# MoE expert blocks: matmul stationary operands widened from CAP (96) to 128 columns, with the spare columns zeroed on the Pool engine

A Trainium2 kernel in raw Bass, reviewed for correctness before it was run.

## The reference

~~~python
import jax, jax.numpy as jnp
from jax import lax
import numpy as np
D_MODEL = 1024
BATCH = 1
SEQ = 512
DEPTH = 1
PLE_DIM = 256
HEAD_DIM = 64
D_CONF = 3 * D_MODEL // 8
D_SHORT = 3 * D_MODEL // 8
D_POOL = D_MODEL - D_CONF - D_SHORT
D_IN = 2 * D_CONF + 3 * D_SHORT + D_POOL
IN_SPLITS = tuple(int(v) for v in np.cumsum([D_CONF, D_CONF, D_SHORT, D_SHORT, D_SHORT]))
CONF_KERNEL = 31
SHORT_KERNEL = 3
POOL_WINDOWS = (2, 4, 8, 16)
N_POOL_GROUPS = len(POOL_WINDOWS)
POOL_GROUP = D_POOL // N_POOL_GROUPS
N_EXPERTS = 32
TOP_K = 4
D_EXPERT = D_MODEL
SWIGLU_LIMIT = 7.0
SWIGLU_ALPHA = 1.702
MOE_BLOCK = 128
LN_EPS = 1e-5
DEEPNORM_ALPHA = float((2 * DEPTH) ** 0.25)
DEEPNORM_BETA = float((8 * DEPTH) ** -0.25)
def layer_norm(x, g, b):
    xf = x.astype(jnp.float32)
    mu = xf.mean(-1, keepdims=True)
    var = jnp.square(xf - mu).mean(-1, keepdims=True)
    y = (xf - mu) * lax.rsqrt(var + LN_EPS)
    return (y * g.astype(jnp.float32) + b.astype(jnp.float32)).astype(x.dtype)
def causal_depthwise_conv(u, w):
    k, c = w.shape
    return lax.conv_general_dilated(
        u, w[:, None, :].astype(u.dtype), window_strides=(1,), padding=[(k - 1, 0)],
        dimension_numbers=("NWC", "WIO", "NWC"), feature_group_count=c)
def multiscale_pool(v, pool_w, pool_scale):
    b, s, _ = v.shape
    vg = v.astype(jnp.float32).reshape(b, s, N_POOL_GROUPS, POOL_GROUP)
    cs = jnp.cumsum(vg, axis=1)
    means = []
    for g, w in enumerate(POOL_WINDOWS):
        c = cs[:, :, g]
        prev = jnp.pad(c[:, : s - w], ((0, 0), (w, 0), (0, 0)))
        cnt = jnp.minimum(jnp.arange(1, s + 1), w).astype(jnp.float32)[None, :, None]
        means.append((c - prev) / cnt)
    pooled = (jnp.stack(means, axis=2) - vg).astype(v.dtype)
    mixed = jnp.einsum("bsgc,gcd->bsgd", pooled, pool_w)
    return mixed.reshape(b, s, D_POOL) * pool_scale
def hybrid_mixer(x, w_in, conv_a_w, conv_a_b, ln_a_g, ln_a_b, conv_b_w, pool_w, pool_scale, w_out):
    z = x @ w_in
    a_val, a_gate, b_gate, c_gate, b_val, pool_in = jnp.split(z, IN_SPLITS, axis=-1)
    u = a_val * jax.nn.sigmoid(a_gate)
    u = causal_depthwise_conv(u, conv_a_w) + conv_a_b
    y_a = jax.nn.silu(layer_norm(u, ln_a_g, ln_a_b))
    y_b = b_gate * causal_depthwise_conv(c_gate * b_val, conv_b_w)
    y_c = multiscale_pool(pool_in, pool_w, pool_scale)
    return jnp.concatenate([y_a, y_b, y_c], axis=-1) @ w_out
def moe_ffn(h, router_w, router_b, w_gate_up, b_gate_up, w_down, b_down):
    bsz, s, d = h.shape
    n = bsz * s
    hf = h.reshape(n, d)
    logits = (hf @ router_w + router_b).astype(jnp.float32)
    top_logits, top_idx = lax.top_k(logits, TOP_K)
    gates = jax.nn.softmax(top_logits, axis=-1)
    e_flat = top_idx.reshape(-1)
    order = jnp.argsort(e_flat)
    e_sorted = e_flat[order]
    tok_sorted = order // TOP_K
    gate_sorted = gates.reshape(-1)[order].astype(h.dtype)
    counts = jnp.bincount(e_flat, length=N_EXPERTS)
    starts = jnp.cumsum(counts) - counts
    padded = (counts + MOE_BLOCK - 1) // MOE_BLOCK * MOE_BLOCK
    pad_ends = jnp.cumsum(padded)
    pad_starts = pad_ends - padded
    dest = pad_starts[e_sorted] + (jnp.arange(n * TOP_K) - starts[e_sorted])
    n_blocks = -(-(n * TOP_K) // MOE_BLOCK) + N_EXPERTS
    n_rows = n_blocks * MOE_BLOCK
    buf = jnp.zeros((n_rows, d), h.dtype).at[dest].set(hf[tok_sorted])
    block_start = jnp.arange(n_blocks) * MOE_BLOCK
    block_expert = jnp.minimum(jnp.searchsorted(pad_ends, block_start, side="right"), N_EXPERTS - 1)
    def expert_block(args):
        xb, e = args
        gu = xb @ w_gate_up[e] + b_gate_up[e]
        gate, up = jnp.split(gu, 2, axis=-1)
        gate = jnp.minimum(gate, SWIGLU_LIMIT)
        up = jnp.clip(up, -SWIGLU_LIMIT, SWIGLU_LIMIT)
        act = (up + 1.0) * gate * jax.nn.sigmoid(SWIGLU_ALPHA * gate)
        return act @ w_down[e] + b_down[e]
    yb = lax.map(expert_block, (buf.reshape(n_blocks, MOE_BLOCK, d), block_expert))
    y_sorted = yb.reshape(n_rows, d)[dest] * gate_sorted[:, None]
    out = jnp.zeros((n, d), h.dtype).at[tok_sorted].add(y_sorted)
    return out.reshape(bsz, s, d)
def first_inputs(seed: int = 0) -> dict:
    key = jax.random.key(seed)
    ks = jax.random.split(key, 23)
    f32 = jnp.float32
    nrm = lambda k, shape, scale: jax.random.normal(k, shape, f32) * scale
    L = DEPTH
    return {
        "x": nrm(ks[0], (BATCH, SEQ, D_MODEL), 1.0),
        "p": nrm(ks[1], (DEPTH, BATCH, SEQ, PLE_DIM), 1.0),
        "w_in": nrm(ks[2], (L, D_MODEL, D_IN), D_MODEL ** -0.5),
        "conv_a_w": nrm(ks[3], (L, CONF_KERNEL, D_CONF), CONF_KERNEL ** -0.5),
        "conv_a_b": nrm(ks[4], (L, D_CONF), 0.02),
        "ln_a_g": 1.0 + nrm(ks[5], (L, D_CONF), 0.05),
        "ln_a_b": nrm(ks[6], (L, D_CONF), 0.02),
        "conv_b_w": nrm(ks[7], (L, SHORT_KERNEL, D_SHORT), SHORT_KERNEL ** -0.5),
        "pool_w": nrm(ks[8], (L, N_POOL_GROUPS, POOL_GROUP, POOL_GROUP), POOL_GROUP ** -0.5),
        "pool_scale": 1.0 + nrm(ks[9], (L, D_POOL), 0.1),
        "w_out": nrm(ks[10], (L, D_MODEL, D_MODEL), DEEPNORM_BETA * D_MODEL ** -0.5),
        "ln1_g": 1.0 + nrm(ks[11], (L, D_MODEL), 0.05),
        "ln1_b": nrm(ks[12], (L, D_MODEL), 0.02),
        "router_w": nrm(ks[13], (L, D_MODEL, N_EXPERTS), D_MODEL ** -0.5),
        "router_b": nrm(ks[14], (L, N_EXPERTS), 0.01),
        "w_gate_up": nrm(ks[15], (L, N_EXPERTS, D_MODEL, 2 * D_EXPERT), D_MODEL ** -0.5),
        "b_gate_up": nrm(ks[16], (L, N_EXPERTS, 2 * D_EXPERT), 0.02),
        "w_down": nrm(ks[17], (L, N_EXPERTS, D_EXPERT, D_MODEL), DEEPNORM_BETA * D_EXPERT ** -0.5),
        "b_down": nrm(ks[18], (L, N_EXPERTS, D_MODEL), 0.02),
        "ple_w_gate": nrm(ks[19], (L, D_MODEL, D_MODEL), D_MODEL ** -0.5),
        "ple_w_proj": nrm(ks[20], (L, PLE_DIM, D_MODEL), DEEPNORM_BETA * PLE_DIM ** -0.5),
        "ln2_g": 1.0 + nrm(ks[21], (L, D_MODEL), 0.05),
        "ln2_b": nrm(ks[22], (L, D_MODEL), 0.02),
    }
def first_block(x, p, w_in, conv_a_w, conv_a_b, ln_a_g, ln_a_b, conv_b_w, pool_w, pool_scale, w_out,
              ln1_g, ln1_b, router_w, router_b, w_gate_up, b_gate_up, w_down, b_down,
              ple_w_gate, ple_w_proj, ln2_g, ln2_b):
    for i in range(DEPTH):
        mix = hybrid_mixer(x, w_in[i], conv_a_w[i], conv_a_b[i], ln_a_g[i], ln_a_b[i], conv_b_w[i],
                           pool_w[i], pool_scale[i], w_out[i])
        h = layer_norm(DEEPNORM_ALPHA * x + mix, ln1_g[i], ln1_b[i])
        ffn = moe_ffn(h, router_w[i], router_b[i], w_gate_up[i], b_gate_up[i], w_down[i], b_down[i])
        ple = jax.nn.sigmoid(h @ ple_w_gate[i]) * (p[i] @ ple_w_proj[i])
        x = layer_norm(DEEPNORM_ALPHA * h + ffn + ple, ln2_g[i], ln2_b[i])
    return x
ATTN_WIDTH = D_MODEL // 2
ATTN_HEADS = 8
ATTN_HEAD_DIM = ATTN_WIDTH // ATTN_HEADS
DILATED_PAIRS = ((128, 1), (512, 4), (2048, 16))
ATTN_BLOCK = 128
ROPE_THETA = 10000.0
HGRN_WIDTH = D_MODEL - ATTN_WIDTH
HGRN_EXPAND = 128
HGRN_HEADS = HGRN_WIDTH // HGRN_EXPAND
HGRN_CHUNK = 16
MIX_WIDTH = ATTN_WIDTH + HGRN_WIDTH
IN_PROJ_WIDTH = 3 * ATTN_WIDTH + 4 * HGRN_WIDTH
FFN_HIDDEN = ((-(-8 * D_MODEL // 3) + 255) // 256) * 256
NORM_EPS = 1e-6
def rmsnorm(x, w):
    xf = x.astype(jnp.float32)
    y = xf * lax.rsqrt(jnp.mean(xf * xf, axis=-1, keepdims=True) + NORM_EPS)
    return (y * w.astype(jnp.float32)).astype(x.dtype)
def rotary(x):
    S, Dh = x.shape[1], x.shape[3]
    half = Dh // 2
    inv_freq = ROPE_THETA ** (-jnp.arange(half, dtype=jnp.float32) / half)
    ang = jnp.arange(S, dtype=jnp.float32)[:, None] * inv_freq[None, :]
    cos = jnp.cos(ang)[None, :, None, :]
    sin = jnp.sin(ang)[None, :, None, :]
    xf = x.astype(jnp.float32)
    x1, x2 = xf[..., :half], xf[..., half:]
    return jnp.concatenate([x1 * cos - x2 * sin, x2 * cos + x1 * sin], axis=-1)
def dilated_window_attention(q, k, v, window, dilation):
    B, S, H, Dh = q.shape
    L = S // dilation
    W = window // dilation
    n_blk = -(-L // ATTN_BLOCK)
    Lp = n_blk * ATTN_BLOCK
    def to_blocks(t):
        t = t.reshape(B, L, dilation, H, Dh).transpose(0, 2, 1, 3, 4)
        t = jnp.pad(t, ((0, 0), (0, 0), (0, Lp - L), (0, 0), (0, 0)))
        return t.reshape(B, dilation, n_blk, ATTN_BLOCK, H, Dh)
    def with_prev(t):
        prev = jnp.pad(t, ((0, 0), (0, 0), (1, 0), (0, 0), (0, 0), (0, 0)))[:, :, :-1]
        return jnp.concatenate([prev, t], axis=3)
    qb = to_blocks(q)
    kc = with_prev(to_blocks(k))
    vc = with_prev(to_blocks(v))
    scores = jnp.einsum('bdnqhe,bdnkhe->bdnhqk', qb, kc) * (Dh ** -0.5)
    qi = jnp.arange(ATTN_BLOCK)[:, None]
    kj = jnp.arange(2 * ATTN_BLOCK)[None, :]
    delta = ATTN_BLOCK + qi - kj
    blk = jnp.arange(n_blk)[:, None, None]
    valid = (delta >= 0) & (delta <= W) & ((blk > 0) | (kj >= ATTN_BLOCK))[...]
    scores = jnp.where(valid[None, None, :, None], scores, -jnp.inf)
    m = jnp.max(scores, axis=-1, keepdims=True)
    p = jnp.exp(scores - m)
    s = jnp.sum(p, axis=-1, keepdims=True)
    out = jnp.einsum('bdnhqk,bdnkhe->bdnqhe', p, vc) / s.transpose(0, 1, 2, 4, 3, 5)
    lse = (m + jnp.log(s))[..., 0].transpose(0, 1, 2, 4, 3)
    out = out.reshape(B, dilation, Lp, H, Dh)[:, :, :L].transpose(0, 2, 1, 3, 4).reshape(B, S, H, Dh)
    lse = lse.reshape(B, dilation, Lp, H)[:, :, :L].transpose(0, 2, 1, 3).reshape(B, S, H)
    return out, lse
def dilated_attention_group(q, k, v):
    B, S, _ = q.shape
    qh = rotary(q.reshape(B, S, ATTN_HEADS, ATTN_HEAD_DIM))
    kh = rotary(k.reshape(B, S, ATTN_HEADS, ATTN_HEAD_DIM))
    vh = v.reshape(B, S, ATTN_HEADS, ATTN_HEAD_DIM).astype(jnp.float32)
    outs, lses = [], []
    for window, dilation in DILATED_PAIRS:
        o, l = dilated_window_attention(qh, kh, vh, window, dilation)
        outs.append(o)
        lses.append(l)
    weights = jax.nn.softmax(jnp.stack(lses, axis=0), axis=0)
    y = jnp.sum(weights[..., None] * jnp.stack(outs, axis=0), axis=0)
    return y.reshape(B, S, ATTN_WIDTH)
def hgrn2_group(q, f_logit, i, g, lb, norm_w):
    B, S, _ = q.shape
    H, Dk, C = HGRN_HEADS, HGRN_EXPAND, HGRN_CHUNK
    N = S // C
    f = lb + (1.0 - lb) * jax.nn.sigmoid(f_logit.astype(jnp.float32))
    log_f = jnp.log(f)
    key = 1.0 - f
    qf = jax.nn.silu(q.astype(jnp.float32))
    def chunks(t):
        return t.reshape(B, N, C, H, Dk).transpose(0, 3, 1, 2, 4)
    qc, kc, vc, lfc = chunks(qf), chunks(key), chunks(i.astype(jnp.float32)), chunks(log_f)
    b = jnp.cumsum(lfc, axis=3)
    causal = jnp.tril(jnp.ones((C, C), dtype=bool))
    diff = b[:, :, :, :, None, :] - b[:, :, :, None, :, :]
    decay = jnp.exp(jnp.where(causal[:, :, None], diff, -jnp.inf))
    scores = jnp.einsum('bhntd,bhnsd,bhntsd->bhnts', qc, kc, decay)
    o_intra = jnp.einsum('bhnts,bhnsv->bhntv', scores, vc)
    b_last = b[:, :, :, -1:, :]
    q_inter = qc * jnp.exp(b)
    k_upd = kc * jnp.exp(b_last - b)
    chunk_decay = jnp.exp(b_last[:, :, :, 0, :])
    def step(state, xs):
        qn, kn, vn, dn = xs
        o = jnp.einsum('bhtd,bhdv->bhtv', qn, state)
        state = dn[..., None] * state + jnp.einsum('bhtd,bhtv->bhdv', kn, vn)
        return state, o
    xs = (jnp.moveaxis(q_inter, 2, 0), jnp.moveaxis(k_upd, 2, 0),
          jnp.moveaxis(vc, 2, 0), jnp.moveaxis(chunk_decay, 2, 0))
    state0 = jnp.zeros((B, H, Dk, Dk), dtype=jnp.float32)
    _, o_inter = lax.scan(step, state0, xs)
    o = o_intra + jnp.moveaxis(o_inter, 0, 2)
    o = o.transpose(0, 2, 3, 1, 4).reshape(B, S, H, Dk)
    o = o * lax.rsqrt(jnp.mean(o * o, axis=-1, keepdims=True) + NORM_EPS)
    o = o.reshape(B, S, HGRN_WIDTH) * norm_w.astype(jnp.float32)
    return o * jax.nn.silu(g.astype(jnp.float32))
def second_inputs(seed: int = 0) -> dict:
    key = jax.random.key(seed)
    ks = jax.random.split(key, 10)
    f32 = jnp.float32
    x = jax.random.normal(ks[0], (BATCH, SEQ, D_MODEL), f32)
    norm1_w = 1.0 + 0.02 * jax.random.normal(ks[1], (DEPTH, D_MODEL), f32)
    w_in = jax.random.normal(ks[2], (DEPTH, D_MODEL, IN_PROJ_WIDTH), f32) * D_MODEL ** -0.5
    lb_logits = 0.5 * jax.random.normal(ks[3], (DEPTH + 1, HGRN_WIDTH), f32)
    hgrn_norm_w = 1.0 + 0.02 * jax.random.normal(ks[4], (DEPTH, HGRN_WIDTH), f32)
    w_out = jax.random.normal(ks[5], (DEPTH, MIX_WIDTH, D_MODEL), f32) * MIX_WIDTH ** -0.5
    norm2_w = 1.0 + 0.02 * jax.random.normal(ks[6], (DEPTH, D_MODEL), f32)
    w_gate_up = jax.random.normal(ks[7], (DEPTH, D_MODEL, 2 * FFN_HIDDEN), f32) * D_MODEL ** -0.5
    w_down = jax.random.normal(ks[8], (DEPTH, FFN_HIDDEN, D_MODEL), f32) * FFN_HIDDEN ** -0.5
    final_norm_w = 1.0 + 0.02 * jax.random.normal(ks[9], (D_MODEL,), f32)
    return {"x": x, "norm1_w": norm1_w, "w_in": w_in, "lb_logits": lb_logits,
            "hgrn_norm_w": hgrn_norm_w, "w_out": w_out, "norm2_w": norm2_w,
            "w_gate_up": w_gate_up, "w_down": w_down, "final_norm_w": final_norm_w}
def second_block(x, norm1_w, w_in, lb_logits, hgrn_norm_w, w_out, norm2_w, w_gate_up, w_down, final_norm_w):
    lb_table = jnp.cumsum(jax.nn.softmax(lb_logits.astype(jnp.float32), axis=0), axis=0)
    h = x
    for l in range(DEPTH):
        u = rmsnorm(h, norm1_w[l])
        proj = jnp.einsum('bsd,de->bse', u, w_in[l])
        a = ATTN_WIDTH
        qa, ka, va = proj[..., :a], proj[..., a:2 * a], proj[..., 2 * a:3 * a]
        o = 3 * a
        w = HGRN_WIDTH
        qb, fb, ib, gb = (proj[..., o:o + w], proj[..., o + w:o + 2 * w],
                          proj[..., o + 2 * w:o + 3 * w], proj[..., o + 3 * w:o + 4 * w])
        ya = dilated_attention_group(qa, ka, va)
        yb = hgrn2_group(qb, fb, ib, gb, lb_table[l], hgrn_norm_w[l])
        mixed = jnp.concatenate([ya, yb], axis=-1).astype(h.dtype)
        h = h + jnp.einsum('bse,ed->bsd', mixed, w_out[l])
        u2 = rmsnorm(h, norm2_w[l])
        gu = jnp.einsum('bsd,df->bsf', u2, w_gate_up[l])
        gate, up = gu[..., :FFN_HIDDEN], gu[..., FFN_HIDDEN:]
        h = h + jnp.einsum('bsf,fd->bsd', jax.nn.silu(gate) * up, w_down[l])
    return rmsnorm(h, final_norm_w)
def setup_inputs(seed=0):
    out = dict(first_inputs(seed))
    for name, value in second_inputs(seed + 1).items():
        if name != "x":
            out[name + "_2"] = value
    return out
def reference(
    x, p, w_in, conv_a_w, conv_a_b, ln_a_g, ln_a_b, conv_b_w, pool_w, pool_scale, w_out, ln1_g,
    ln1_b, router_w, router_b, w_gate_up, b_gate_up, w_down, b_down, ple_w_gate, ple_w_proj,
    ln2_g, ln2_b, norm1_w_2, w_in_2, lb_logits_2, hgrn_norm_w_2, w_out_2, norm2_w_2,
    w_gate_up_2, w_down_2, final_norm_w_2,
):
    x = first_block(
        x, p, w_in, conv_a_w, conv_a_b, ln_a_g, ln_a_b, conv_b_w, pool_w, pool_scale, w_out,
        ln1_g, ln1_b, router_w, router_b, w_gate_up, b_gate_up, w_down, b_down, ple_w_gate,
        ple_w_proj, ln2_g, ln2_b,
    )
    return second_block(
        x, norm1_w_2, w_in_2, lb_logits_2, hgrn_norm_w_2, w_out_2, norm2_w_2, w_gate_up_2,
        w_down_2, final_norm_w_2,
    )
_drawn_inputs = setup_inputs
def setup_inputs(seed=0):
    import zlib
    import numpy as np
    out = dict(_drawn_inputs(seed))
    spreads = {}
    factors = {'conv_a_b': 2.698,
     'ln_a_b': 3.908,
     'router_b': 2.71,
     'b_gate_up': 7.932,
     'b_down': 5.238,
     'norm1_w_2': 4.296,
     'hgrn_norm_w_2': 6.846,
     'norm2_w_2': 13.47,
     'final_norm_w_2': 7.444}
    for name, (base, spread) in spreads.items():
        noise = np.random.default_rng([zlib.crc32(name.encode()), seed]).standard_normal(out[name].shape)
        drawn = base * np.exp(spread * noise) if base else spread * noise
        out[name] = __import__('jax').numpy.asarray(drawn.astype(out[name].dtype))
    for name, factor in factors.items():
        out[name] = (out[name] * factor).astype(out[name].dtype)
    return out
~~~

## The kernel before

This version passed the check below.

Parts that the change does not touch are left out, as marked.

~~~python
from contextlib import ExitStack
import numpy as np
import concourse.bass as bass
from concourse import mybir
ALU = mybir.AluOpType
ACT = mybir.ActivationFunctionType
AX = mybir.AxisListType
F32 = mybir.dt.float32
F32R = mybir.dt.float32r
I32 = mybir.dt.int32
U32 = mybir.dt.uint32
P = 128
S = 512
D = 1024
KT = D // P
TT = S // P
C_CONF = 384
NC_T = C_CONF // P
D_POOL = 256
CONV_A = 31
CONV_B = 3
POOL_PAD = 16
E = 32
TOPK = 4
ALPHA = float(2 ** 0.25)
LN_EPS = 1e-5
NORM_EPS = 1e-6
LIMIT = 7.0
SW_ALPHA = 1.702
TOP_GATE = float(LIMIT / (1.0 + np.exp(-SW_ALPHA * LIMIT)))
CAP = 96
BLOCKS = (S * TOPK + E * (CAP - 1)) // CAP
TABLE = BLOCKS + 2
LEAST_BLOCKS = -(-S * TOPK // CAP)
MAX_PER_EXPERT = -(-S // CAP)
META = 64
NB_META = 56
META_T = META - 1
META_LAST = META - 2
CHUNKS = 2
GU_PIECES = 8
PIECES = 12
ORDER = [0, 1, 10, 11, 2, 3, 4, 5, 6, 7, 8, 9]
PLACE = [ORDER.index(i) for i in range(PIECES)]
PAIRS = 4
HEADS = 8
DH = 64
SCALE = DH ** -0.5
HG_HEADS = 4
LEVELS = 9
AHEAD = 4
TILE_LEVELS = 7
VT_STEPS = [3 * KT, 3 * KT + 4, 4 * KT] + [4 * KT + (3 * n + 1) // 2 for n in range(1, 22)] + [8 * KT] * 9
VT_ORDER = [(g, k) for g in range(4) for k in range(KT)] \
    + [(g, k) for half in range(2) for g in (4, 5) for k in range(4 * half, 4 * half + 4)] \
    + [(g, k) for g in (6, 7) for k in range(KT)]
VT_DONE = [next(u for u in range(HEADS * TT) if VT_STEPS[u + 1] > VT_ORDER.index((g, KT - 1))) for g in range(3, 8)]
O_AT = [24, 26, 28, 30]
FFN = 2816
FFN_T = FFN // P
NEG = -1.0e30
RING = 6
CH = 4096
HW = CH // 2
PRE = 10
PRE_SLOT = [0, 1, 3, 0, 1, 2, 3, 5, 4, 3]
RING2 = 3
HALVES = 14
LAST_HALF = 4
AT_ROW = [q * S - P * (q * (q - 1) // 2) for q in range(TT + 1)]
AT_HEAD = AT_ROW[TT]
FFN_HALVES = FFN_T + FFN_T // 2
FRAW = 3
FPAIRS = 3
PAR = {}
# ... lines 76 to 82 left out
N_PAR = _at
# ... lines 84 to 94 left out
def build(nc, a):
    ctx = ExitStack()
    with ctx:
        def sb(name, shape, dt=F32):
            return ctx.enter_context(nc.sbuf_tensor(name, shape, dt))
        def sem(name):
            return ctx.enter_context(nc.semaphore(name))
        parts = [CH, CH, CH, CH, 2 * CH]
        with ExitStack() as alias:
            ring_r = [alias.enter_context(nc.sbuf_tensor(f"ring_r{n}", [P, w], F32R)) for n, w in enumerate(parts)]
            room_r = alias.enter_context(nc.sbuf_tensor("room_r", [P, 24576], F32R))
# ... lines 106 to 118 left out
        bank = [ctx.enter_context(nc.psum_tensor(f"bank{i}", [P, 512], F32)) for i in range(8)]
        def v(at, n):
            return room[:, at:at + n]
        def vr(at, n):
            return room_r[:, at:at + n]
        def ring_at(at, n, of=None):
# ... lines 125 to 138 left out
        zw_lo = [None, ring_at(CH, CH, ring_r), ring_at(3 * CH, CH, ring_r), ring_at(0, CH, ring_r), ring_at(CH, KT * P, ring_r)]
        zw_hi = [None, ring_at(2 * CH, CH, ring_r), vr(20480, CH), vr(0, CH), ring_at(CH + KT * P, KT * P, ring_r)]
        z = v(4096, 17 * S).rearrange("p (j t) -> p j t", j=17)
        UP = 544
        upad = v(12800, NC_T * UP).rearrange("p (i t) -> p i t", i=NC_T)
        cpad = v(14432, NC_T * 516).rearrange("p (i t) -> p i t", i=NC_T)
        PP = S + POOL_PAD
        ppad = v(15980, 2 * PP).rearrange("p (i t) -> p i t", i=2)
        invcnt = v(17036, 2 * S).rearrange("p (i t) -> p i t", i=2)
        pwin = v(18060, 2 * PP).rearrange("p (i t) -> p i t", i=2)
        mu_a = v(19116, S)
        rs_a = v(19628, S)
        AV, AG, CG, BV, BG, PL = [0, 2, 4], [1, 3, 5], [6, 8, 10], [7, 9, 11], [14, 15, 16], [12, 13]
        mixT = [z[:, j, :] for j in AV + BG + PL]
        hn = v(20480, TT * D).rearrange("p (i d) -> p i d", i=TT)
        acc = v(16384, TT * D).rearrange("p (i d) -> p i d", i=TT)
        hT = v(0, KT * S).rearrange("p (k t) -> p k t", k=KT)
        pT = v(15360, 2 * S).rearrange("p (k t) -> p k t", k=2)
        sgate = [v(22528 + n * S, S) for n in range(4)]
        pproj = [v(14336, S), v(14848, S), v(8192, S), v(8704, S)]
        bdn = v(11264, D)
        GT = v(9216, S)
        oh = v(9728, TT * TOPK * E).rearrange("p (i k e) -> p i k e", i=TT, k=TOPK)
        ohw = v(10240, TT * TOPK * E).rearrange("p (i k e) -> p i k e", i=TT, k=TOPK)
        mask = v(10752, TT * E).rearrange("p (i e) -> p i e", i=TT)
        gmat = v(10880, TT * E).rearrange("p (i e) -> p i e", i=TT)
        pos = v(11008, TT * E).rearrange("p (i e) -> p i e", i=TT)
        logit = v(11136, TT * E).rearrange("p (i e) -> p i e", i=TT)
        cmp_be = v(4096, NB_META * E)
        plet = v(6656, S)
        lgT = v(5888, S)
        braw = v(20480, 4 * 512)
        bias_tab = vr(12288, 4 * 512)
        sel_cur = vr(7680, CAP)
        sel_all = v(7808, NB_META)
        xg = v(4096, D)
        xT_hi = vr(0, KT * P).rearrange("p (k s) -> p k s", k=KT)
        xT_lo = vr(1024, KT * P).rearrange("p (k s) -> p k s", k=KT)
        up_sb = v(5120, 512)
        sig_sb = v(5632, 512)
        act_sb = [v(6144, 512), v(6656, 512)]
        actT_hi = vr(2048, KT * P).rearrange("p (k s) -> p k s", k=KT)
        actT_lo = vr(3072, KT * P).rearrange("p (k s) -> p k s", k=KT)
        y_sb = v(8192, D)
        raw_w = [ring_at(n * HW, HW) for n in range(PIECES)]
        w_lo = [ring_at(n * HW, HW, ring_r) for n in range(PIECES)]
        w_hi = [vr(at, HW) for at in (20480, 22528, 14336, 9216)]
        idx_tok = sb("idx_tok", [P, 1], U32)
        idx_row = sb("idx_row", [P, 1], U32)
        gate_cur = sb("gate_cur", [P, 1])
        places = sb("places", [P, TABLE, 4], U32)
        mv8 = sb("mv8", [P, TT, 8])
        mi8 = sb("mi8", [P, TT, 8], U32)
        mif = sb("mif", [P, TT, 8])
        gate = sb("gate", [P, TT, TOPK])
        gsum = sb("gsum", [P, TT])
        destf = sb("destf", [P, TT * TOPK])
        dest = sb("dest", [P, TT * TOPK], U32)
        cnt = v(7232, 4 * E).rearrange("p (n e) -> p n e", n=4)
        metaf = v(7168, META)
        stats = sb("stats", [P, 2, 6])
        mva = sb("mva", [P, TT, 2])
        rstd = sb("rstd", [P, 8])
        att_s = sb("att_s", [P, 3 * AHEAD])
        uT_hi = vr(0, KT * S).rearrange("p (k t) -> p k t", k=KT)
        uT_lo = [ring_at(4 * CH + HG_HEADS * AT_HEAD + n * S, S, ring_r) for n in range(6)] \
            + [ring_at(3 * CH + n * S, S, ring_r) for n in (0, 7)]
# ... lines 206 to 216 left out
        AT = ring_at(4 * CH, HG_HEADS * AT_HEAD)
# ... lines 218 to 228 left out
        QB = [0, P, 3 * P, 6 * P]
# ... lines 230 to 232 left out
        un2 = ring_at(4 * CH, CH).rearrange("p (i d) -> p i d", i=TT)
        u2T_hi = vr(0, KT * S).rearrange("p (k t) -> p k t", k=KT)
        u2T_lo = vr(20480, KT * S).rearrange("p (k t) -> p k t", k=KT)
        p_hi = [ring_at(n * CH, HW, ring_r) for n in range(RING2)]
        p_raw = [ring_at(n * CH + HW, HW) for n in range(RING2)]
# ... lines 238 to 246 left out
        h_dram = nc.dram_tensor("h_rows", (S, D), F32).ap()
        sum_dram = nc.dram_tensor("sum_rows", (S + CAP, D), F32).ap()
        slot_dram = nc.dram_tensor("slot_rows", (TABLE * CAP, 4), U32).ap()
        names = """xT_in consts_in xtok_in start_in ln1_rows_in late_in table_zeroed h_out scattered y_out z_ready z_evac
            pads_ready conv_ready sq_ready mean_ready var_ready std_ready ln_a_ready sgl_ready pool_in_ready
            pool_ready short_ready zhi_done zlo_done lgT_ready pool_out_ready mixT_ready mix_ready mix_evac v1_ready s1_ready hn_ready hT_done_a
            hT_done_v hnT_ready h_ready router_ready mask_ready pos_ready e_ready ex_ready meta_ready dest_ready
            gm_ready gT_ready GT_ready pleg_ready plep_ready ple_parts ple_evac bdn_ready bdn_done idx_in sum_begun
            idx_kept tok_kept rows_in bias_in bias_one bias_hi bias_split sel_ready hi_done lo_done used gate_done
            sig_done act_ready xt_ready x_hi x_lo turned act_hi act_lo y_copied ln2_rows_in fin_row_in c2_in s2_ready x2_ready ss_ready
            un_ready unT_ready uT_done_a uT_done_v p_ready p_evac hsig_ready rot_done fK_ready lv_ready lv_upd
# ... lines 258 to 303 left out
        def _(sp):
# ... lines 305 to 318 left out
            T = sp.value_load(meta[0:1, META_T:META_T + 1], min_val=LEAST_BLOCKS, max_val=BLOCKS)
            last = sp.value_load(meta[0:1, META_LAST:META_LAST + 1], min_val=LEAST_BLOCKS - 1, max_val=BLOCKS - 1)
            def block_loads(b, first):
                expert = sp.value_load(meta[0:1, bass.ts(b, 1)], min_val=0, max_val=E - 1)
                for i in range(PIECES):
                    if not first:
# ... lines 325 to 327 left out
                    elif i == 8:
                        sp.wait_ge(s["pleg_ready"], 2 * TT)
                    sp.dma_start(raw_w[i], a["wmoe"][bass.ts(expert, 1), i].rearrange("o p n -> (o p) n"))\
                      .then_inc(raw_in[i], 16)
            block_loads(0, True)
            sp.wait_ge(s["h_ready"], 2 * TT)
            sp.dma_start(rowvec[:, 0:D], a["rows"][2:3, :].broadcast_to([P, D])).then_inc(s["ln2_rows_in"], 16)
            sp.dma_start(rowvec[:, D:2 * D], a["rows"][3:4, :].broadcast_to([P, D])).then_inc(s["ln2_rows_in"], 16)
            with sp.Fori(1, BLOCKS) as b:
                with sp.If(b < T):
                    block_loads(b, False)
            for n in range(HALVES):
                if n < RING2:
# ... lines 341 to 354 left out
            for f in range(FFN_HALVES):
# ... lines 356 to 363 left out
                if f == 2 * FRAW:
                    sp.wait_ge(s["o2_ready"], 2 * TT)
                    sp.dma_start(rowvec[:, 0:D], a["rows"][4:5, :].broadcast_to([P, D])).then_inc(s["fin_row_in"], 16)
            for i in range(TT):
                sp.wait_ge(s["out_ready"], i + 1)
# ... lines 369 to 371 left out
        def _(pool):
# ... lines 373 to 382 left out
                pool.tensor_tensor(acc[:, i, :], hn[:, i, :], rowvec[:, 0:D], ALU.mult).then_inc(s["h_ready"], 1)
                pool.wait_ge(s["h_ready"], 2 * i + 1)
                pool.tensor_tensor(acc[:, i, :], acc[:, i, :], rowvec[:, D:2 * D], ALU.add).then_inc(s["h_ready"], 1)
                pool.wait_ge(s["h_ready"], 2 * i + 2)
                pool.dma_start(h_dram[i * P:(i + 1) * P, :], acc[:, i, :]).then_inc(s["h_out"], 16)
            pool.wait_ge(s["hnT_ready"], KT)
            pool.dma_start(braw, a["bgu"]).then_inc(s["bias_in"], 16)
            pool.wait_ge(s["bias_in"], 16)
            up_bias = braw.rearrange("p (c h n) -> p c h n", c=CHUNKS, h=2)[0:2 * E, :, 1, :]
            pool.tensor_scalar(up_bias, up_bias, 1.0, None, ALU.add).then_inc(s["bias_one"], 1)
            pool.wait_ge(s["table_zeroed"], 16)
            pool.wait_ge(s["dest_ready"], 1)
            for i in range(TT):
                for k in range(TOPK):
                    c = i * TOPK + k
                    pool.indirect_dma_start(slot_dram, bass.IndirectOffsetOnAxis(ap=dest[:, c:c + 1], axis=0),
                                            pairs[:, 4 * c:4 * c + 4], None).then_inc(s["scattered"], 16)
            pool.wait_ge(s["scattered"], 16 * TT * TOPK)
            pool.dma_start(places_row, slot_dram.rearrange("(p n) o -> p (n o)", p=CAP)).then_inc(s["idx_in"], 16)
            pool.wait_ge(s["idx_in"], 16)
            pool.wait_ge(s["h_out"], 16 * TT)
            pool.wait_ge(s["meta_ready"], 3)
            T = pool.value_load(meta[0:1, META_T:META_T + 1], min_val=LEAST_BLOCKS, max_val=BLOCKS)
            def wait_counted(name, value):
                pool.wait_ge(s[name], value)
                pool.sem_inc(s["pool_waited"], 1)
            def gather(b):
                pool.tensor_copy(idx_tok[0:CAP, :], places[0:CAP, bass.ds(b, 1), 1]).then_inc(s["tok_kept"], 1)
                wait_counted("tok_kept", b + 1)
                pool.indirect_dma_start(xg[0:CAP, :], None, h_dram,
                                        bass.IndirectOffsetOnAxis(ap=idx_tok[0:CAP, :], axis=0))\
                    .then_inc(s["rows_in"], 16)
            def select(b):
                pool.tensor_copy(sel_cur, sel_all[:, bass.ds(b, 1)].broadcast_to([P, CAP])).then_inc(s["sel_ready"], 1)
            def keep_rows(b):
                pool.tensor_copy(idx_row[0:CAP, :], places[0:CAP, bass.ds(b, 1), 0]).then_inc(s["idx_kept"], 1)
                pool.tensor_copy(gate_cur[0:CAP, :], places[0:CAP, bass.ds(b, 1), 2].bitcast(F32)).then_inc(s["idx_kept"], 1)
            def rows_out(b):
                wait_counted("y_copied", b * 2 + 2)
                wait_counted("idx_kept", b * 2 + 2)
                pool.indirect_dma_start(sum_dram, bass.IndirectOffsetOnAxis(ap=idx_row[0:CAP, :], axis=0),
                                        y_sb[0:CAP, :], None, bounds_check=S + CAP - 1, compute_op=ALU.add)\
                    .then_inc(s["y_out"], 16)
            def block_pool(b, first):
                wait_counted("rows_in", b * 16 + 16)
                wait_counted("xt_ready", b + 1)
                gather(b + 1)
                if not first:
                    rows_out(b - 1)
                    wait_counted("y_out", b * 16)
                keep_rows(b)
                wait_counted("used", after(b, PLACE[4]))
                select(b + 1)
            gather(0)
            select(0)
            for i in range(TT):
                pool.wait_ge(s["bdn_done"], 2 * i + 2)
                pool.dma_start(sum_dram[i * P:(i + 1) * P, :], acc[:, i, :]).then_inc(s["sum_begun"], 16)
            block_pool(0, True)
            pool.wait_ge(s["sum_begun"], 16 * TT)
            with pool.Fori(1, BLOCKS + 1) as b:
                with pool.If(b <= T):
                    with pool.If(b < T):
                        block_pool(b, False)
                    with pool.If(b == T):
                        rows_out(b - 1)
        @block.scalar
        def _(act):
            act.dma_start(par[:, :], a["par"]).then_inc(s["consts_in"], 16)
            act.dma_start(cst[:, :], a["cst"]).then_inc(s["consts_in"], 16)
            act.dma_start(invcnt, a["invcnt"].rearrange("p (i t) -> p i t", i=2)).then_inc(s["consts_in"], 16)
            act.dma_start(poolw[:, :, :], a["poolw"].rearrange("p (i t) -> p i t", i=2)).then_inc(s["consts_in"], 16)
            act.dma_start(rw[:, :, :], a["rw"].rearrange("p (k e) -> p k e", k=KT)).then_inc(s["consts_in"], 16)
            act.dma_start(rb[:, :], a["rb"].broadcast_to([P, E])).then_inc(s["consts_in"], 16)
            act.dma_start(eiota[:, :], a["eiota"].broadcast_to([P, E])).then_inc(s["consts_in"], 16)
            act.dma_start(pairs[:, :].bitcast(I32), a["pairs"]).then_inc(s["consts_in"], 16)
            act.dma_start(blockid[:, :], a["blockid"].broadcast_to([P, META])).then_inc(s["consts_in"], 16)
            def z_hi(c):
                chunk(act, c)
                act.activation(zw_hi[c], zw_raw[c], ACT.Copy).then_inc(s["zhi_done"], 1)
            act.wait_ge(s["start_in"], 32)
            act.wait_ge(s["xT_in"], 32)
            act.activation(x_hi[:, 0:KT // 2, :], xT[:, 0:KT // 2, :], ACT.Copy).then_inc(s["zhi_done"], 1)
            act.activation(x_hi[:, KT // 2:KT, :], xT[:, KT // 2:KT, :], ACT.Copy).then_inc(s["zhi_done"], 1)
            z_hi(1)
            for j in range(17):
                dst = ppad[:, j - PL[0], POOL_PAD:PP] if j in PL else z[:, j, :]
                if j == PL[0]:
                    act.wait_ge(s["pads_ready"], 1)
                act.wait_ge(s["z_ready"], j + 1)
# ... lines 473 to 476 left out
            for r in range(2):
                act.dma_start(rowvec[:, r * D:(r + 1) * D], a["rows"][r:r + 1, :].broadcast_to([P, D]))\
                   .then_inc(s["ln1_rows_in"], 16)
            for i in range(NC_T):
# ... lines 481 to 504 left out
            act.activation(gate[:, :, :], gate[:, :, :], ACT.Exp).then_inc(s["ex_ready"], 1)
            def split_hi(b, s_, first=False, last=False):
                landed(act, b, s_)
                if not first or s_ >= 8:
# ... lines 509 to 521 left out
            def ple_gate(g):
                act.wait_ge(s["pleg_ready"], g + 1)
                if g >= 4:
                    act.wait_ge(s["ple_evac"], g - 3)
# ... lines 526 to 530 left out
            def gathered_hi(b):
                act.wait_ge(s["xt_ready"], b + 1)
                for q in range(2):
                    ins = act.activation(xT_hi[:, 4 * q:4 * q + 4, 0:CAP],
                                         xt_bank(b, q)[:, 0:4 * CAP].rearrange("p (k s) -> p k s", k=4), ACT.Copy)
                ins.then_inc(s["x_hi"], 1)
            for g in range(2 * TT):
                if g == 2 * TT - 1:
                    act.wait_ge(s["pleg_ready"], 2 * TT)
                    gathered_hi(0)
                ple_gate(g)
                if g == 2 * TT - 2:
                    split_hi(0, 0, True)
                if g == 2:
                    act.wait_ge(s["gT_ready"], 1)
                    act.activation(GT[0:E, :], bank[6][0:E, :], ACT.Copy).then_inc(s["GT_ready"], 1)
                if g == 1:
                    act.wait_ge(s["bias_one"], 1)
                    act.activation(bias_tab, braw, ACT.Copy).then_inc(s["bias_hi"], 1)
            act.wait_ge(s["meta_ready"], 3)
            T = act.value_load(meta[0:1, META_T:META_T + 1], min_val=LEAST_BLOCKS, max_val=BLOCKS)
# ... lines 552 to 555 left out
            def turned_hi(b, c):
                act.wait_ge(s["turned"], b * CHUNKS + (c + 1))
                act.activation(actT_hi[:, 4 * c:4 * c + 4, 0:CAP],
                               bank[4 + c][:, 0:4 * CAP].rearrange("p (k s) -> p k s", k=4), ACT.Copy)\
                   .then_inc(s["act_hi"], 1)
            def outputs(b):
                act.wait_ge(s["used"], after(b + 1, 3))
                act.wait_ge(s["idx_kept"], b * 2 + 2)
                for n in range(2):
                    act.activation(y_sb[0:CAP, n * 512:(n + 1) * 512], bank[6 + n][0:CAP, :], ACT.Copy,
                                   scale=gate_cur[0:CAP, :]).then_inc(s["y_copied"], 1)
            def first_chunk(b, first=False):
                sigmoids(b, 0)
                split_hi(b, 9, first)
                split_hi(b, 10, first)
                turned_hi(b, 0)
                split_hi(b, 11, first)
            split_hi(0, 1, True)
            for s_ in range(4, 9):
                split_hi(0, s_, True)
            first_chunk(0, True)
            with act.Fori(1, BLOCKS + 1) as b:
                with act.If(b <= T):
# ... lines 579 to 590 left out
                    with act.If(b == T):
                        sigmoids(b - 1, 1)
                        split_hi(b, 2, last=True)
                        turned_hi(b - 1, 1)
                        split_hi(b, 3)
# ... lines 596 to 730 left out
        def _(pe):
            def accumulate(out, pairs):
# ... lines 733 to 735 left out
                return ins
            def product(out, x_hi, x_lo, w_hi, w_lo, start, stop):
                pe.matmul(out, x_hi, w_hi, start=start, stop=False, skip_group_check=True)
                pe.matmul(out, x_hi, w_lo, start=False, stop=False, skip_group_check=True)
                return pe.matmul(out, x_lo, w_hi, start=False, stop=stop, skip_group_check=True)
            pe.wait_ge(s["start_in"], 32)
            w0 = slot(0).rearrange("p (q k c) -> p q k c", q=2, k=KT)
            def first_tile(j, ks):
                for k in ks:
                    ins = pe.matmul(bank[j][:, :], w0[:, j // 2, k, j % 2 * P:(j % 2 + 1) * P], xT[:, k, :], start=(k == 0), stop=(k == KT - 1),
                                    skip_group_check=True)
                return ins
            for j in range(2):
# ... lines 749 to 755 left out
            def z_tile(j):
# ... lines 757 to 761 left out
                for k in range(KT):
                    ins = product(bank[j % 4][:, :], hi[:, k, at:at + P], lo[:, k, at:at + P], x_hi[:, k, :], x_lo[:, k, :],
                                  k == 0, k == KT - 1)
                ins.then_inc(s["z_ready"], 1)
            def mix(g, tiles):
                i, n = divmod(g, 2)
                w = chunk(pe, 5 + n).rearrange("p (k c) -> p k c", k=KT)
                for k in tiles:
                    ins = pe.matmul(bank[g][:, :], mixT[k][:, i * P:(i + 1) * P], w[:, k, :], start=(k == NC_T),
                                    stop=(k == NC_T - 1), skip_group_check=True)
                return ins
            for j in range(4, 17):
# ... lines 774 to 816 left out
            def ple_gate(g):
                i, n = divmod(g, 2)
                w = chunk(pe, 7 + n).rearrange("p (k c) -> p k c", k=KT)
                accumulate(bank[1 + g % 2][:, :], [(hT[:, k, i * P:(i + 1) * P], w[:, k, :]) for k in range(KT)])\
                    .then_inc(s["pleg_ready"], 1)
            def ple(g):
                ple_proj(g)
# ... lines 824 to 846 left out
                                       xg[0:CAP, k * P:(k + 1) * P], ident[0:CAP, 0:CAP])
                ins.then_inc(s["xt_ready"], 1)
            def bias_down(g):
                i, n = divmod(g, 2)
                if g >= 2:
                    pe.wait_ge(s["bdn_done"], g - 1)
                else:
                    pe.wait_ge(s["meta_ready"], 1)
                accumulate(bank[5 * (g % 2)][:, :], [(GT[0:E, i * P:(i + 1) * P], bdn[0:E, n * 512:(n + 1) * 512])])\
                    .then_inc(s["bdn_ready"], 1)
            ple(2)
            ple(3)
            pe.wait_ge(s["GT_ready"], 1)
            for g in range(4, 2 * TT):
                ple(g)
                if g == 2 * TT - 2:
                    gathered(0)
                bias_down(2 * g - 8)
                bias_down(2 * g - 7)
            pe.wait_ge(s["meta_ready"], 3)
            T = pe.value_load(meta[0:1, META_T:META_T + 1], min_val=LEAST_BLOCKS, max_val=BLOCKS)
            pe.wait_ge(s["ple_parts"], 2 * TT)
            pe.wait_ge(s["bdn_done"], 2 * TT)
            pe.wait_ge(s["bias_split"], 1)
            def turn(b, c):
                pe.wait_ge(s["act_ready"], b * CHUNKS + (c + 1))
                for r in range(4):
                    ins = pe.transpose(bank[4 + c][:, r * CAP:(r + 1) * CAP],
                                       act_sb[c][0:CAP, r * P:(r + 1) * P], ident[0:CAP, 0:CAP])
                ins.then_inc(s["turned"], 1)
            def biases(c):
                for h in range(2):
                    q = 2 * c + h
                    pe.matmul(bank[q][0:CAP, :], sel_cur, bias_tab[:, q * 512:(q + 1) * 512], start=True, stop=False,
                              skip_group_check=True)
            def gate_up(b, s_, first=False):
                i = ORDER[s_]
                c, at = divmod(i, 4)
                pe.wait_ge(s["lo_done"], after(b, s_))
                hi, lo = (w.rearrange("p (k h n) -> p k h n", k=2, h=2) for w in (w_hi[s_ % PAIRS], w_lo[i]))
                for q in range(2):
                    k = 2 * at + q
                    for h in range(2):
                        ins = product(bank[2 * c + h][0:CAP, :], xT_hi[:, k, 0:CAP], xT_lo[:, k, 0:CAP],
                                      hi[:, q, h, :], lo[:, q, h, :], False, k == KT - 1)
                        if k == KT - 1 and h == 0:
                            ins.then_inc(s["gate_done"], 1)
                ins.then_inc(s["used"], counted(first, s_))
            def down(b, s_, edge=False):
                i = ORDER[s_]
                d = i - GU_PIECES
                pe.wait_ge(s["lo_done"], after(b, s_))
                hi, lo = (w.rearrange("p (r c) -> p r c", r=2) for w in (w_hi[s_ % PAIRS], w_lo[i]))
                for r in range(2):
                    k = 2 * d + r
                    for n in range(2):
                        ins = product(bank[6 + n][0:CAP, :], actT_hi[:, k, 0:CAP], actT_lo[:, k, 0:CAP],
                                      hi[:, r, n * 512:(n + 1) * 512], lo[:, r, n * 512:(n + 1) * 512],
                                      k == 0, k == KT - 1)
                ins.then_inc(s["used"], counted(edge, s_))
            def rest_of_down(b, last=False):
                pe.wait_ge(s["act_lo"], b * CHUNKS)
                down(b, 2, last)
                down(b, 3)
            def block_pe(b, first):
                pe.wait_ge(s["x_lo"], b + 1)
                pe.wait_ge(s["sel_ready"], b + 1)
                biases(0)
                gate_up(b, 0, first)
                gate_up(b, 1, first)
                if not first:
                    rest_of_down(b)
                gate_up(b, 4)
                gate_up(b, 5)
                biases(1)
                gate_up(b, 6)
                gate_up(b, 7)
                turn(b, 0)
                gate_up(b, 8)
                gate_up(b, 9)
                gathered(b + 1)
                if not first:
                    pe.wait_ge(s["y_copied"], b * 2)
                pe.wait_ge(s["act_lo"], b * CHUNKS + 1)
                down(b, 10)
                down(b, 11)
                turn(b, 1)
            block_pe(0, True)
            with pe.Fori(1, BLOCKS + 1) as b:
                with pe.If(b <= T):
                    with pe.If(b < T):
                        block_pe(b, False)
                    with pe.If(b == T):
                        rest_of_down(b, True)
            pe.wait_ge(s["sel_ready"], T + 1)
            pe.wait_ge(s["y_copied"], T * 2)
            for i in range(TT):
# ... lines 944 to 948 left out
            def p_tile(j):
# ... lines 950 to 960 left out
                for k in range(KT):
                    if j == 0:
                        pe.wait_ge(s["uT_done_v"], k + 1)
                    ins = product(bank[j % 2][:, :], hi[:, k, c:c + P], lo[:, k, c:c + P], uT_hi[:, k, :], uT_lo[k],
                                  k == 0, k == KT - 1)
                ins.then_inc(s["p_ready"], 1)
            def level(n):
# ... lines 968 to 972 left out
                for h in range(HG_HEADS):
                    q0 = h * S
                    if n <= TILE_LEVELS:
                        for j in range(TT):
                            at = q0 + j * P
                            ins = pe.matmul(bank[2 + h][:, j * P:(j + 1) * P], hK[:, at:at + P], hQ[:, at:at + P],
                                            start=True, stop=True)
                    elif n == TILE_LEVELS + 1:
                        for j in range(2):
                            at = q0 + 2 * j * P
                            ins = pe.matmul(bank[2 + h][:, j * P:(j + 1) * P], hK[:, at:at + P],
                                            hQ[:, at + P:at + 2 * P], start=True, stop=True)
                    else:
                        for j in range(2):
                            ins = pe.matmul(bank[2 + h][:, 2 * j * P:2 * (j + 1) * P],
                                            hK[:, q0 + j * P:q0 + (j + 1) * P], hQ[:, q0 + 2 * P:q0 + 4 * P],
                                            start=True, stop=True)
                ins.then_inc(s["lv_ready"], 1)
            for j in range(8):
# ... lines 992 to 997 left out
            def vt_step(n):
# ... lines 999 to 1004 left out
                i = g % 4
                ins = product(bank[6 + g % 2][:, :], uT_hi[:, k, i * P:(i + 1) * P], uT_lo[k][:, i * P:(i + 1) * P], hi, lo,
                              k == 0, k == KT - 1)
                if k == KT - 1:
                    ins.then_inc(s["vt_ready"], 1)
            def hgrn_out(j):
# ... lines 1011 to 1014 left out
                for h in range(HG_HEADS):
                    for q in range(j + 1):
                        ins = pe.matmul(bank[6][:, h * P:(h + 1) * P], at_cols(h, q, j * P, P),
                                        i_tok[:, q, h * P:(h + 1) * P], start=(q == 0), stop=(q == j), skip_group_check=True)
                ins.then_inc(s["o_ready"], 1)
            def hgrn_turn(j):
# ... lines 1021 to 1026 left out
            def scores(u):
# ... lines 1028 to 1032 left out
                pe.matmul(bank[u % 2][:, 0:(i + 1) * P], qkT[lo:lo + DH, m, i * P:(i + 1) * P],
                          qkT[lo:lo + DH, 4 + m, 0:(i + 1) * P], start=True, stop=True).then_inc(s["sc_ready"], 1)
            def probs_T(u):
                h, i = divmod(u, TT)
# ... lines 1037 to 1042 left out
            def values(u):
# ... lines 1044 to 1048 left out
                for j in range(i + 1):
                    ins = pe.matmul(bank[5][lo:lo + DH, i * P:(i + 1) * P], v_tok[:, j, h * DH:(h + 1) * DH],
                                    pTa[i][:, j * P:(j + 1) * P], start=(j == 0), stop=(j == i), skip_group_check=True)
                ins.then_inc(s["pv_ready"], 1)
            def w_out(g, first, last):
                i, n = divmod(g, 2)
                w = out_rows(pe, n)
                for k in range(first, last):
                    ins = pe.matmul(bank[g][:, :], mixed[k][:, i * P:(i + 1) * P], w[:, k, :], start=(k == 0), stop=(k == KT - 1),
                                    skip_group_check=True)
                if last == KT:
                    ins.then_inc(s["o2_ready"], 1)
# ... lines 1061 to 1104 left out
            for f in range(FFN_T):
# ... lines 1106 to 1109 left out
                for n in range(2):
                    for k in range(KT):
                        if f == 0 and n == 0:
                            pe.wait_ge(s["u2T_lo"], k + 1)
                        ins = product(bank[2 * (f % 2) + n][:, :], hi[:, k, n * P:(n + 1) * P], lo[:, k, n * P:(n + 1) * P],
                                      u2T_hi[:, k, :], u2T_lo[:, k, :], k == 0, k == KT - 1)
                    ins.then_inc(s["f_ready"], 1)
            pe.wait_ge(s["f_evac"], FFN_T)
            for c in range(FFN_T // 2):
# ... lines 1119 to 1122 left out
                for i in range(TT):
                    for n in range(2):
                        for r in range(2):
                            k = 2 * c + r
                            ins = product(bank[2 * i + n][:, :], kt_hi[:, k % 4, i * P:(i + 1) * P],
                                          kt_lo[:, k % 4, i * P:(i + 1) * P], hi[:, r, n * 512:(n + 1) * 512],
                                          lo[:, r, n * 512:(n + 1) * 512], k == 0, k == FFN_T - 1)
# ... lines 1130 to 1134 left out
        def _(dve):
# ... lines 1136 to 1230 left out
            step(dve.tensor_tensor(logit, bank[7][:, 0:TT * E].rearrange("p (i e) -> p i e", i=TT),
                                   rb[:, :].unsqueeze(1).broadcast_to([P, TT, E]), ALU.add))
            for i in range(TT):
                step(dve.max(mv8[:, i, :], logit[:, i, :]))
                step(dve.max_index(mi8[:, i, :], mv8[:, i, :], logit[:, i, :]))
            step(dve.tensor_copy(mif[:, :, :], mi8[:, :, :]))
            step(dve.tensor_tensor(oh, eiota[:, :].unsqueeze(1).unsqueeze(1).broadcast_to([P, TT, TOPK, E]),
                                   mif[:, :, 0:TOPK].unsqueeze(3).broadcast_to([P, TT, TOPK, E]), ALU.is_equal))
            dve.tensor_reduce(mask, oh.rearrange("p i k e -> p i e k"), AX.X, ALU.add).then_inc(s["mask_ready"], 1)
# ... lines 1240 to 1283 left out
            dve.tensor_tensor(bias_tab[E:2 * E, :], braw[E:2 * E, :], bias_tab[E:2 * E, :].bitcast(F32), ALU.subtract)\
               .then_inc(s["bias_split"], 1)
            def split_lo(b, s_, edge=False):
                i = ORDER[s_]
                dve.wait_ge(s["hi_done"], after(b, s_))
# ... lines 1289 to 1321 left out
            T = dve.value_load(meta[0:1, META_T:META_T + 1], min_val=LEAST_BLOCKS, max_val=BLOCKS)
# ... lines 1323 to 1328 left out
            def activations(b, c):
# ... lines 1330 to 1335 left out
                dve.scalar_tensor_tensor(act_sb[c][0:CAP, :], sig, TOP_GATE, up, ALU.min, ALU.mult)\
                   .then_inc(s["act_ready"], 1)
            def first_chunk(b, first=False):
                activations(b, 0)
                split_lo(b, 9, first)
# ... lines 1341 to 1433 left out
            for n in range(LEVELS + 1):
# ... lines 1435 to 1439 left out
                elif n < LEVELS:
                    L = 1 << (n - 1)
# ... lines 1442 to 1444 left out
                    N = HG_HEADS * S // (2 * L)
# ... lines 1446 to 1559 left out
def constants():
# ... lines 1561 to 1585 left out
    for n in range(TILE_LEVELS):
        L = 1 << n
# ... lines 1588 to 1590 left out
def kernel(**inputs):
# ... lines 1592 to 1629 left out
    arrays["par"] = np.concatenate(
        [per_channel(x["conv_a_w"][0]), per_channel(x["conv_a_b"]), per_channel(x["ln_a_g"]), per_channel(x["ln_a_b"]),
# ... lines 1632 to 1634 left out
         np.tile(np.array([[LN_EPS, NORM_EPS]], np.float32), (P, 1)), c.pop("expert")], axis=1)
# ... lines 1636 to 1654 left out
    for k, val in arrays.items():
        handles[k[3:]] = nc.dram_tensor(k, val.shape, mybir.dt.from_np(val.dtype), kind="ExternalInput").ap()
    handles["out"] = nc.dram_tensor("out_0", (S, D), F32, kind="ExternalOutput").ap()
# ... lines 1658 to 1661 left out
~~~

## The change

Each expert block holds CAP = 96 rows, so its bias, gate/up and down matmuls loaded stationary operands of 96 columns. The change gives them all 128 columns, so that the weight load can take the fast path that wants a full-width operand. The 32 spare columns of `xT_hi`, `xT_lo`, `actT_hi` and `actT_lo` are zeroed once, after `hT` is dead and before the first block. `sel_cur` grows to 128 broadcast columns, and everything after the matmuls still reads only the first CAP rows.

~~~diff
--- before.py
+++ after.py
@@ -168,9 +168,10 @@
         plet = v(6656, S)
         lgT = v(5888, S)
         braw = v(20480, 4 * 512)
         bias_tab = vr(12288, 4 * 512)
-        sel_cur = vr(7680, CAP)
+        sel_cur = vr(7680, P)
+        spare_cols = v(0, 4 * KT * P).rearrange("p (k s) -> p k s", k=4 * KT)[:, :, CAP:P]
         sel_all = v(7808, NB_META)
         xg = v(4096, D)
         xT_hi = vr(0, KT * P).rearrange("p (k s) -> p k s", k=KT)
         xT_lo = vr(1024, KT * P).rearrange("p (k s) -> p k s", k=KT)
@@ -412,9 +413,9 @@
                 pool.indirect_dma_start(xg[0:CAP, :], None, h_dram,
                                         bass.IndirectOffsetOnAxis(ap=idx_tok[0:CAP, :], axis=0))\
                     .then_inc(s["rows_in"], 16)
             def select(b):
-                pool.tensor_copy(sel_cur, sel_all[:, bass.ds(b, 1)].broadcast_to([P, CAP])).then_inc(s["sel_ready"], 1)
+                pool.tensor_copy(sel_cur, sel_all[:, bass.ds(b, 1)].broadcast_to([P, P])).then_inc(s["sel_ready"], 1)
             def keep_rows(b):
                 pool.tensor_copy(idx_row[0:CAP, :], places[0:CAP, bass.ds(b, 1), 0]).then_inc(s["idx_kept"], 1)
                 pool.tensor_copy(gate_cur[0:CAP, :], places[0:CAP, bass.ds(b, 1), 2].bitcast(F32)).then_inc(s["idx_kept"], 1)
             def rows_out(b):
@@ -433,10 +434,13 @@
                 keep_rows(b)
                 wait_counted("used", after(b, PLACE[4]))
                 select(b + 1)
             gather(0)
-            select(0)
-            for i in range(TT):
+            for i in range(TT):
+                if i == TT - 1:
+                    pool.wait_ge(s["pleg_ready"], 2 * TT)
+                    step(pool.memset(spare_cols, 0.0))
+                    select(0)
                 pool.wait_ge(s["bdn_done"], 2 * i + 2)
                 pool.dma_start(sum_dram[i * P:(i + 1) * P, :], acc[:, i, :]).then_inc(s["sum_begun"], 16)
             block_pool(0, True)
             pool.wait_ge(s["sum_begun"], 16 * TT)
@@ -876,9 +880,9 @@
                 ins.then_inc(s["turned"], 1)
             def biases(c):
                 for h in range(2):
                     q = 2 * c + h
-                    pe.matmul(bank[q][0:CAP, :], sel_cur, bias_tab[:, q * 512:(q + 1) * 512], start=True, stop=False,
+                    pe.matmul(bank[q][:, :], sel_cur, bias_tab[:, q * 512:(q + 1) * 512], start=True, stop=False,
                               skip_group_check=True)
             def gate_up(b, s_, first=False):
                 i = ORDER[s_]
                 c, at = divmod(i, 4)
@@ -886,9 +890,9 @@
                 hi, lo = (w.rearrange("p (k h n) -> p k h n", k=2, h=2) for w in (w_hi[s_ % PAIRS], w_lo[i]))
                 for q in range(2):
                     k = 2 * at + q
                     for h in range(2):
-                        ins = product(bank[2 * c + h][0:CAP, :], xT_hi[:, k, 0:CAP], xT_lo[:, k, 0:CAP],
+                        ins = product(bank[2 * c + h][:, :], xT_hi[:, k, :], xT_lo[:, k, :],
                                       hi[:, q, h, :], lo[:, q, h, :], False, k == KT - 1)
                         if k == KT - 1 and h == 0:
                             ins.then_inc(s["gate_done"], 1)
                 ins.then_inc(s["used"], counted(first, s_))
@@ -899,9 +903,9 @@
                 hi, lo = (w.rearrange("p (r c) -> p r c", r=2) for w in (w_hi[s_ % PAIRS], w_lo[i]))
                 for r in range(2):
                     k = 2 * d + r
                     for n in range(2):
-                        ins = product(bank[6 + n][0:CAP, :], actT_hi[:, k, 0:CAP], actT_lo[:, k, 0:CAP],
+                        ins = product(bank[6 + n][:, :], actT_hi[:, k, :], actT_lo[:, k, :],
                                       hi[:, r, n * 512:(n + 1) * 512], lo[:, r, n * 512:(n + 1) * 512],
                                       k == 0, k == KT - 1)
                 ins.then_inc(s["used"], counted(edge, s_))
             def rest_of_down(b, last=False):
~~~

## The check

The check is the build for the chip, then a run in the instruction-level simulator with its race detector on. The run must end, and the outputs must be finite and agree with the reference within bounds. The ways it can end:

A. it passes
B. a data race: two accesses to the same memory (SBUF, PSUM or DRAM) that nothing orders, a PSUM bank conflict among them
C. a semaphore race: a wait that different increments can meet, or an increment or clear that is not ordered with a wait and can change what the wait sees
D. deadlock or hang: instructions wait on each other for ever, whether the build finds the cycle, the simulator stops, or the run times out
E. NaN or inf turns up in an output or on the way
F. wrong values: finite, but they differ from the reference by more than the check allows
G. a read of memory that was never written or still holds another tile's data, or an access out of bounds
H. the build refuses the kernel: no space, an operand or instruction that the hardware rules do not allow, or a check of the builder such as low-precision accumulation
I. the chip stops the program with an error

## The review, before the run

**Spare columns: coverage.** The four operands lie at room offsets 0, 1024, 2048 and 3072, each `KT * P` = 1024 wide. `spare_cols` views 0..4095 as 32 groups of 128 and takes columns 96..127. That is exactly the tail of each k-tile in all four. The visible writers, `gathered_hi` and `turned_hi`, store only `0:CAP`. The DVE lo writers are not shown, but their PSUM source holds only CAP columns per tile. The zeros should therefore last through every trip.

**Spare columns: against hT.** `hT = v(0, KT * S)` covers the same 4096 words, and PE reads it in `ple_gate`. The memset follows `pool.wait_ge(s["pleg_ready"], 2 * TT)`, and 8 is the count after the last gate matmul. ACT already uses the same wait before it writes `xT_hi` over `hT`. ACT may run beside the memset, but its columns 0..95 are disjoint from 96..127. Only a detector that used bounding ranges would object.

**Spare columns: against the PE reads.** The order is memset, `step`, `select(0)` with `sel_ready` += 1, then `pe.wait_ge(s["sel_ready"], b + 1)` ahead of `biases(0)`. The GPSIMD page of the Trainium skill says that consecutive Pool instructions are no barrier between cores; `step` presumably waits for the memset. DVE uses `step(ins)` in this way for dependent chains.

**Least trusted place.** The definition of `step` visible to the Pool function lies in omitted lines. The Pool code shown uses explicit `then_inc`/`wait_ge` or `wait_counted`. If `step` is local to the DVE function, the build stops with a name error. Omitted lines at the head of the Pool function set up several pads and may well hold a Pool `step`. No new semaphore was added to `names`, which fits a helper that already exists.

**Deadlock.** Pool now waits for `pleg_ready` 8 at i = 3, after `bdn_done` 2, 4 and 6. PE issues `bias_down` 0..5 at g = 4..6, before `ple(7)`, and `ple(7)` needs nothing from `select(0)`. `gathered(0)` needs `gather(0)`, which still comes first. `bdn_done` 8 is waited for only afterwards. No cycle appears.

**Counts.** `sel_ready` is 1 + T after the loop, as PE's `T + 1` wait expects. `used`, `gate_done`, `turned` and `y_copied` are untouched.

**sel_cur.** It now ends at 7807 and `sel_all` starts at 7808, so they abut without overlap. `cnt` ends at 7359 and `y_sb` starts at 8192. The broadcast writes all 128 columns.

**PSUM.** Outputs now cover all four quadrants of banks 0–3, 6 and 7.
- `biases` opens with `start=True` over 512 columns of all 128 partitions. `down` opens at k = 0, which is s_ = 10. By the PSUM page, the first matmul clears bits per bank and written quadrant, so rows 96..127 are reset too.
- Rows 96..127 of banks 0–3 receive bias plus zero, and those of banks 6–7 receive zero. All are finite, and visible readers take `0:CAP`.
- Earlier full-height users of these banks are closed by `ple_parts`, `bdn_done` and `x_lo`. Those waits already had to protect rows 0..95 of the same accesses.
- The next phase is gated by `y_copied` T*2, as before.

**Shapes and dtypes.** Stationary [128,128], moving [128,512] and output [128,512] fill one bank and match. The memset goes through the F32 view while PE reads the F32R alias. Zero has the same bits in both. A builder rule on who produced an F32R operand would have to look across the alias.

**Numerics.** Output rows are independent of one another, so rows 0..95 get the same sums as before.

**Reuse after the loop.** Later writers of 0..4095 and 7680..7807 must already wait for the same PE reads and the last `select`.

Chances: A 0.70, B 0.06, C 0.02, D 0.03, E 0.01, F 0.03, G 0.02, H 0.12, I 0.01.

Forecast: A

## The result

The version read memory that it had not written, or went out of bounds.

~~~text
RuntimeError: Attempt to read data for sbuf tensor room_r (id: 11) accessed memory that's potentially conflicting with
  - room (line 99, 
~~~

## The repair

A later version passed the same check. Against the failing version:

~~~diff
--- before.py
+++ after.py
@@ -164,19 +164,19 @@
         gmat = v(10880, TT * E).rearrange("p (i e) -> p i e", i=TT)
         pos = v(11008, TT * E).rearrange("p (i e) -> p i e", i=TT)
         logit = v(11136, TT * E).rearrange("p (i e) -> p i e", i=TT)
         cmp_be = v(4096, NB_META * E)
         plet = v(6656, S)
         lgT = v(5888, S)
         braw = v(20480, 4 * 512)
         bias_tab = vr(12288, 4 * 512)
         sel_cur = vr(7680, P)
-        spare_cols = v(0, 4 * KT * P).rearrange("p (k s) -> p k s", k=4 * KT)[:, :, CAP:P]
+        spare_cols = vr(0, 4 * KT * P).rearrange("p (k s) -> p k s", k=4 * KT)[:, :, CAP:P]
         sel_all = v(7808, NB_META)
         xg = v(4096, D)
         xT_hi = vr(0, KT * P).rearrange("p (k s) -> p k s", k=KT)
         xT_lo = vr(1024, KT * P).rearrange("p (k s) -> p k s", k=KT)
         up_sb = v(5120, 512)
         sig_sb = v(5632, 512)
         act_sb = [v(6144, 512), v(6656, 512)]
         actT_hi = vr(2048, KT * P).rearrange("p (k s) -> p k s", k=KT)
         actT_lo = vr(3072, KT * P).rearrange("p (k s) -> p k s", k=KT)
@@ -432,19 +432,19 @@
                     rows_out(b - 1)
                     wait_counted("y_out", b * 16)
                 keep_rows(b)
                 wait_counted("used", after(b, PLACE[4]))
                 select(b + 1)
             gather(0)
             for i in range(TT):
                 if i == TT - 1:
                     pool.wait_ge(s["pleg_ready"], 2 * TT)
-                    step(pool.memset(spare_cols, 0.0))
+                    step(pool.memset(spare_cols.bitcast(F32), 0.0))
                     select(0)
                 pool.wait_ge(s["bdn_done"], 2 * i + 2)
                 pool.dma_start(sum_dram[i * P:(i + 1) * P, :], acc[:, i, :]).then_inc(s["sum_begun"], 16)
             block_pool(0, True)
             pool.wait_ge(s["sum_begun"], 16 * TT)
             with pool.Fori(1, BLOCKS + 1) as b:
                 with pool.If(b <= T):
                     with pool.If(b < T):
                         block_pool(b, False)
~~~

## Which parts matter

Each of these was run through the same check:

- only the part of the repair at lines 173 to 173 (from `spare_cols = v(0, 4 * KT * P).rearrange("p (k s) -> p k s", k=4 * KT)[`) of the failing version: was refused by the build ("AssertionError: memset: ap has dtype dt.float32r, which MEMSET cannot write (the compiler back end fails NEFF generation with NCC_IXCG864, an ISA check); memset a float32 bitcast of the access pattern instead, ap.bitcast(dt.float32), which fills it with the constant's float32 bits (a float32r matmul truncates the low 12 mantissa bits of whatever the tile holds) /   line 1662, in kernel: build(nc, handles) /   line 372, in build: @block.gpsimd")
- only the part of the repair at lines 441 to 441 (from `step(pool.memset(spare_cols, 0.0))`) of the failing version: read memory that it had not written, or went out of bounds, as before

## Why

**The fault.** Room words 0..4095 of each partition have two names. `room_r` is an F32R tensor, allocated inside the `alias` stack, and `vr(at, n)` slices it. `room` is the F32 tensor that `v(at, n)` slices. The message places `room` at "line 99". Counting back from the marked gap, that is the `return ctx.enter_context(nc.sbuf_tensor(...))` inside `sb`.

The change zeroes the spare columns through one name and reads them through the other:

- Writer: `spare_cols = v(0, 4 * KT * P)...[:, :, CAP:P]`, so `step(pool.memset(spare_cols, 0.0))` writes through `room`.
- Readers: `xT_hi`, `xT_lo`, `actT_hi` and `actT_lo` are all `vr(...)`. The matmuls now take `xT_hi[:, k, :]` and `actT_hi[:, k, :]`, 128 columns instead of 96.

After the memset, columns 96..127 of each 128-wide group were last written as `room`. Columns 0..95 of `xT_hi`, for example, are written through `room_r` by ACT in `gathered_hi`. A 128-column operand therefore mixes 96 columns written under its own name with 32 written under the other. The simulator refuses this read: "Attempt to read data for sbuf tensor room_r (id: 11) accessed memory that's potentially conflicting with - room (line 99,".

The version before did not meet this, because its operands stopped at `0:CAP` and never touched the spare columns.

In code order, the first PE read that covers spare columns is in `block_pe(0, True)`. There `biases(0)` comes first. It reads `sel_cur`, which is `vr(7680, P)` and is filled to full width through that same name. Then `gate_up(0, 0)` has i = 0, c = 0, at = 0, so its first product reads `xT_hi[:, 0, :]`. The message as printed names no instruction, so this is the likely reader and not a proven one.

**The repair.** The run of parts decides.

- Line 173 alone (`v` to `vr`) puts the write under `room_r`, but the build then refuses the memset: "ap has dtype dt.float32r, which MEMSET cannot write".
- Line 441 alone (`.bitcast(F32)`) recasts a view that is already F32. The run fails as before.
- Both together pass. Line 173 removes the fault. Line 441 has nothing to do with the refused read, and is needed only because line 173 makes the destination float32r. The bitcast keeps the access pattern on the `room_r` tensor while giving MEMSET a dtype it can write.

If the two names start at the same address, as the shared offsets and waits in the code imply, both versions write the same zero bits to the same bytes at the same point. No wait, count or shape differs. The repair is then a correction of which tensor owns the bytes, not of any value or order.

The same runs show that `step` is usable in the Pool function and that the widened operands and PSUM outputs pass.

**Not settled.** The message is cut off, so neither the address nor the instruction is seen. The allocation of `room` lies in omitted lines. That the checker goes by the last writer's tensor is inferred from the message and from the effect of line 173.

## On a chip

Probably only the checker objects. The SBUF page of the Trainium skill describes an operand as a start address with steps and counts, so no tensor name reaches the chip, and zero has the same bits in both dtypes. This assumes that `room` and `room_r` share a base address; the allocation of `room` is in omitted lines, and no chip run is shown.

## The review in hindsight

The review stood at the right place and passed on: "The memset goes through the F32 view while PE reads the F32R alias. Zero has the same bits in both." It treated the alias as a question of value, and then of a builder rule on F32R producers. It did not ask whether the simulator keeps ownership of bytes per tensor. G got 0.02.

The shown code gave a hint. In the shown lines, the F32R buffers of the expert blocks that PE reads are named through `vr` or `ring_r`, and the shown ACT, Pool and DVE writes fill them under that name: `sel_cur`, `xT_hi`, `actT_hi`, `bias_tab`. In the shown DVE line that needs F32 access to `bias_tab`, the code writes `bias_tab[E:2 * E, :].bitcast(F32)` and does not reach for the `v` name. `spare_cols` was a view written as `v` whose bytes PE then read as `vr`, with no write through `vr` in between in the shown code.

The "Spare columns: coverage" paragraph was right that the offsets match; the question left open was through which tensor the bytes are written.

The place it trusted least, `step`, was sound: the repaired version calls it in the Pool function and passes. The checks of the deadlock, counts and PSUM match the repaired run.

## What to carry to other kernels

Where two tensors cover the same SBUF bytes, check for each read that the bytes were last written through the same tensor, and not only that the offsets and values agree. A change that widens an operand deserves this check on the added columns, since their writer may differ from the writer of the old ones. To fill a float32r buffer with memset, keep the tensor and bitcast the access pattern to float32; the build refuses a float32r memset. The build message adds that a float32r matmul truncates the low 12 mantissa bits of what the tile holds, which leaves zero unchanged but has to be checked for another constant.
